# A change to a kernel

A Trainium2 kernel in raw Bass. Each change is traced through the code before it is run; then its result is given, and at the end why.

## The inputs

From the reference program:

~~~python
D_MODEL = 1024
BATCH = 1
SEQ = 256
DEPTH = 4
N_MIXERS = 4
HEAD_DIM = 64
RMS_EPS = 1e-6
NEG_INF = -1e30
TINY = 1e-30
Q_BLOCK = 128
A_HEADS = D_MODEL // HEAD_DIM
A_KV_HEADS = A_HEADS // 4
A_GROUP = A_HEADS // A_KV_HEADS
A_CMP_BLOCK = 32
A_CMP_STRIDE = 16
A_CMP_HIDDEN = 4 * HEAD_DIM
A_SEL_BLOCK = 64
A_SEL_TOPK = 16
A_WINDOW = 512
A_Q_BLOCK = 64
A_FORCE_BONUS = 1e3
A_SPLITS = (A_HEADS * HEAD_DIM,) + (A_KV_HEADS * HEAD_DIM,) * 6 + (3 * A_HEADS, D_MODEL)
A_IN = sum(A_SPLITS)
B_HEADS = D_MODEL // (2 * HEAD_DIM)
B_IN = 4 * D_MODEL
C_PATTERNS = ((128, 1), (512, 4), (2048, 16))
C_GROUPS = 3
C_HEADS = 4
C_V_DIM = D_MODEL // C_HEADS
C_Q_BLOCK = 64
C_IN = 2 * C_GROUPS * C_HEADS * HEAD_DIM + 2 * D_MODEL
D_HEADS = D_MODEL // HEAD_DIM
D_IN = 4 * D_MODEL
DEPTH_2 = 1
GRID_W = 64
NA_HEADS = 8
NA_HEAD_DIM = 64
NA_WIN_ROWS_MAX = 8
NA_WIN_COLS = 16
NA_WIDTH = NA_HEADS * NA_HEAD_DIM
MLA_HEADS = 8
MLA_Q_RANK = 256
MLA_KV_RANK = 128
MLA_NOPE_DIM = 64
def setup_inputs(seed=0):
    out = dict(first_inputs(seed))
    for name, value in second_inputs(seed + 1).items():
        if name != "x":
            out[name + "_2"] = value
    return out
def setup_inputs(seed=0):
    import zlib
    import numpy as np
    out = dict(_drawn_inputs(seed))
    spreads = {}
    factors = {'a_cmp_pos_k': 3.764,
     'b_lambda': 3.749,
     'b_sub_gain': 3.378,
     'b_ada_2': 4.562,
     'g_norm1_2': 8.0,
     'w_in_2': 3.036,
     'g_na_q_2': 8.0,
     'g_na_k_2': 8.0,
     'na_rpb_2': 8.0,
     'g_q_lat_2': 8.0,
     'w_uq_2': 8.0,
     'g_kv_lat_2': 8.0,
     'w_ukv_2': 4.933,
     'g_mla_q_2': 8.0,
     'g_mla_k_2': 8.0,
     'w_proj_na_2': 4.07,
     'w_proj_mla_2': 4.943,
     'w_out_2': 3.256,
     'g_norm2_2': 32.714,
     'e_bias_2': 12.843}
    for name, (base, spread) in spreads.items():
        noise = np.random.default_rng([zlib.crc32(name.encode()), seed]).standard_normal(out[name].shape)
        drawn = base * np.exp(spread * noise) if base else spread * noise
        out[name] = jnp.asarray(drawn.astype(out[name].dtype))
    for name, factor in factors.items():
        out[name] = (out[name] * factor).astype(out[name].dtype)
    return out
~~~

## The kernel

This version passes the check below. Parts that the changes do not touch are left out, as marked.

~~~python
import math
import numpy as np
import concourse.bass as bass
from concourse import mybir
from contextlib import ExitStack
S, D, P, T = 256, 1024, 128, 2
DC = D // P
HD = 64
RING = 3
SLOT = 4096
N_CMP, CMP_L, CMP_ST = 15, 32, 16
A_COLS = dict(q=0, kc=1024, vc=1280, ks=1536, vs=1792, kw=2048, vw=2304, gl=2560, z=2608)
# ... lines 13 to 21 left out
for _n, _w in (("pre", 4 * DC), ("g1", DC), ("g2", DC), ("c", DC), ("naq", 1), ("nak", 1), ("qlat", 2),
# ... lines 23 to 58 left out
    before = (p < q).astype(np.float32)
# ... lines 60 to 72 left out
def build(nc, A, out):
# ... lines 74 to 80 left out
    with ctx:
        def sb(name, *shape, dt=f32, stack=ctx):
            return stack.enter_context(nc.sbuf_tensor(name, [shape[0], int(np.prod(shape[1:]))], dt))
# ... lines 84 to 89 left out
        u_ = sb("u", P, T * D)
        V_ = sb("V", P, T * D)
        mod = sb("mod", P, 6 * D)
        w2_ = sb("w2", P, 4 * 64)
# ... lines 94 to 99 left out
        with ExitStack() as layers:
            uT_ = sb("uT", P, DC * S, stack=layers)
# ... lines 102 to 107 left out
            z_ = sb("z", P, T * D, stack=layers)
            gpost = sb("gpost", P, D, stack=layers)
        with ExitStack() as projections:
            uTl_ = sb("input_low", P, DC * S, dt=f32r, stack=projections)
            uTh_ = sb("input_high", P, DC * S, dt=f32r, stack=projections)
# ... lines 113 to 115 left out
        sb("over_uT", P, DC * S)
# ... lines 117 to 133 left out
        u = u_[:, :].rearrange("p (t n) -> p t n", t=T)
# ... lines 135 to 137 left out
        z = z_[:, :].rearrange("p (t n) -> p t n", t=T)
# ... lines 139 to 141 left out
        w2 = w2_[:, :].rearrange("p (v c n) -> p v c n", v=2, c=2)
        def small(a, n):
            return sm[:, a:a + n]
        ssq, lnv, rstd = small(0, 16), small(16, 16), small(32, 16)
# ... lines 146 to 172 left out
        o_done = sem("o_done")
        dch, ach, pch, pech = sem("dve_chain"), sem("act_chain"), sem("pool_chain"), sem("pe_chain")
        s_sq = sem("ready_for_rstd")
        s_rstd = sem("act_result")
        s_ms, s_hs, s_root = sem("mean_squares_ready"), sem("head_squares_ready"), sem("inverse_roots_ready")
        s_u = sem("u_ready")
        s_uT = sem("uT_ready")
        s_qkv = sem("qkv_ready")
# ... lines 181 to 243 left out
            def up(self, name, by=1):
                self.n[name] = self.n.get(name, 0) + by
                return self.n[name]
# ... lines 247 to 254 left out
            def link(self, ins):
                self.tick(ins)
                self.own()
# ... lines 258 to 273 left out
        UA, UB, UC, UN, UM = [], [], [], [], []
        for br in range(2):
            for hp in range(8):
                UA.append([head(QK[64 * i:64 * i + 64, hp, :], QK[64 * i:64 * i + 64, 8 + 4 * br + hp // 2, :],
                                16 + 16 * br + 2 * hp + i, (256 * br + 64 * (hp // 2), 64), 2 * hp + i) for i in range(2)])
        for hh in range(8):
            UB.append([head(QK[64 * i:64 * i + 64, hh, :], QK[64 * i:64 * i + 64, 8 + hh, :],
                            2 * hh + i, (128 * hh, 128), 2 * hh + i) for i in range(2)])
        for x in (0, 2, 4, 1, 3, 5):
            UC.append([head(QK[64 * i:64 * i + 64, x, :], QK[64 * i:64 * i + 64, 6 + x, :],
                            2 * x + i, (256 * ((2 * x + i) % 4), 256), 2 * x + i) for i in range(2)])
        for x in range(4):
            UN.append([head(QK[64 * i:64 * i + 64, x, :], QK[64 * i:64 * i + 64, 4 + x, :],
# ... lines 287 to 338 left out
        def cols(ap, a, n):
            return [(0, 8 * n, ap[:, a:a + n].rearrange("(c p) n -> p c n", p=P), n)]
        aw, bw, cw, dw, ew = A["a_w_in"][0], A["b_w_in"][0], A["c_w_in"][0], A["d_w_in"][0], A["w_in_2"][0]
        MOD = [cols(A["w_ada_2"][0], 512 * j, 512) for j in range(12)]
        LA = [cols(aw, c, n) for c, n in ((1024, 512), (0, 512), (512, 512), (2608, 512), (2560, 48), (3120, 512), (1536, 512), (2048, 512))]
        LA_CMP = [[(0, SLOT, A["a_cmp_w1_k"][0].rearrange("(c p) n -> p c n", p=P), 256)]]
        LB = [cols(bw, 512 * j, 512) for j in (6, 7, 4, 0, 1, 2, 3, 5)]
        LC = [cols(cw, 512 * j, 512) for j in (5, 6, 3, 0, 1, 2, 4)]
        LD = [cols(dw, 512 * j, 512) for j in (6, 7, 4, 0, 1, 2, 3, 5)]
        LE = [cols(ew, 1536, 416)] + [cols(ew, 512 * j, 512) for j in range(3)] + [cols(ew, 1952 + 512 * j, 512) for j in range(4)]
        LE_UP = [[(0, 1536, A["w_uq_2"][0].rearrange("(c p) n -> p c n", p=P), 768),
                  (1536, 1024, A["w_ukv_2"][0].rearrange("(c p) n -> p c n", p=P), 1024)]]
        LE_PROJ = [[(0, SLOT, A[n][0].rearrange("(c p) n -> p c n", p=P), 1024)] for n in ("w_proj_na_2", "w_proj_mla_2")]
        def outw(ap):
            return [cols(ap, 512 * j, 512) for j in range(2)]
# ... lines 354 to 364 stand in the diff
            return stream
        def closing(w_out):
            a, b = outw(w_out)
# ... lines 368 to 383 stand in the diff
        STREAM += [(None, 1, 0)]
# ... lines 385 to 393 stand in the diff
        SPLITS, at, fills, loaded = [], 0, 0, [0] * RING
        for loads, f, _ in STREAM:
            fills += f
            if loads is not None:
                loaded[at % RING] += 16 * len(loads)
                if any(loads is x for x in LA + LB + LC + LD + LE):
                    SPLITS.append((at % RING, loaded[at % RING], fills, loads[0][1]))
                at += 1
        FIRST = [sum(len(x) for x in (LA, LB, LC, LD)[:i]) for i in range(5)]
        GAINS = [lambda k, i=i: (pc("pre", i * DC + k), None) for i in range(4)] + [lambda k: (gs[:, k:k + 1], modc[:, k:k + 1])]
        block = ctx.enter_context(nc.Block())
        @block.sync
        def _(sp):
            sp.dma_start(h[:, :, :], A["x"][0].rearrange("(t p) n -> p t n", p=P)).then_inc(s_h, 16)
            n, fills, done_at, halves = 0, 0, [], 0
            for loads, f, ahead in STREAM:
                fills += f
                if loads is None:
# ... lines 412 to 415 left out
                if loads is LE[1]:
# ... lines 417 to 428 left out
                halves += ahead is HALF
                done_at.append((s_oa, halves) if ahead is HALF else (acc_done, fills + ahead))
# ... lines 431 to 474 left out
        def _(pe):
# ... lines 476 to 510 left out
            CH = [(128 * k, 128) for k in range(DC)]
            def tile_transposes(src, releaser="td"):
                for t in range(T):
                    pe.wait_ge(s_u, c.up("u"))
                    for k in range(0, DC, 4):
# ... lines 516 to 521 left out
            def mm_T(bank, w2_, col, n=256):
                for f in range(n // 128):
                    k = 0
                    for d in range(DC):
                        for y, x in PARTS:
                            last = nc.tensor.matmul(bank[:, 256 * f:256 * f + 256],
                                                    w2_[x][:, d, col + 128 * f:col + 128 * f + 128], in2[y][:, d, :],
                                                    start=(k == 0), stop=(k == 3 * DC - 1))
                            k += 1
                return last
            def mm_P(out_, w2_, t, col, n):
                k = 0
                for d in range(DC):
                    for x, y in PARTS:
                        last = nc.tensor.matmul(out_, in2[x][:, d, 128 * t:128 * t + 128], w2_[y][:, d, col:col + n],
                                                start=(k == 0), stop=(k == 3 * DC - 1))
                        k += 1
                return last
            def mm_R(out_, w, t, col, n, lhs=None, kc=DC):
                for d in range(kc):
                    last = nc.tensor.matmul(out_, uT[:, (lhs or 0) + d, 128 * t:128 * t + 128], w[:, d, col:col + n],
# ... lines 543 to 558 left out
                else:
                    mm_P(a[:, 0:n], w, 0, 0, n)
                    last = mm_P(b[:, 0:n], w, 1, 0, n)
                last.then_inc(acc_done, 1)
            def norm_in():
                for t in tile_transposes(u):
                    pass
                pe.wait_ge(s_uT, c.up("uT", 2))
            def one_tile(src, t):
                for k in range(0, DC, 4):
                    b = tr("td")
                    for j in range(4):
                        last = nc.tensor.transpose(b[:, 128 * j:128 * j + 128], src[:, t, 128 * (k + j):128 * (k + j) + 128], ident[:, :])
                    last.then_inc(tr_done, 1)
            def split_block(n):
                i = c.w % RING
# ... lines 575 to 583 stand in the diff
                        last = nc.tensor.matmul(out_, in2[x][:, d, 128 * t:128 * t + 128], w2_[y][:, d, 0:n],
                                                start=(k == 0), stop=(k == 3 * DC - 1))
                        k += 1
                return last
            def opening(n=512, n_=512):
                lows, w = split_block(n)
# ... lines 590 to 600 stand in the diff
            def modulation():
                w = slot()[:, :].rearrange("p (c n) -> p c n", n=512)
                a, _b = acc("d")
                for d in range(DC):
                    g = 32 * (d % 4)
                    last = nc.tensor.matmul(a[g:g + 32, :], last_bc(siluc[:, d:d + 1], 32)[:, 0, :], w[:, d, :],
                                            start=(d < 4), stop=(d >= 4))
                last.then_inc(acc_done, 1)
            def scores(un, nk0, releaser="d"):
                a, b = acc(releaser)
                for x, bk in ((un[0], a), (un[1], b)):
                    nc.tensor.matmul(bk[:, 0:256], x["q"][:, 128:256], x["k"][:, 0:256], start=True, stop=True)
                    last = nc.tensor.matmul(bk[:, 256:256 + nk0], x["q"][:, 0:128], x["k"][:, 0:nk0],
                                            start=True, stop=True)
                last.then_inc(acc_done, 1)
            def head_values(blocks, x, buf, dv, ready):
# ... lines 617 to 625 left out
            def attention(units, blocks, dv, last_block, more_at, mods_after=()):
                nk0 = 128 if blocks is CAUSAL else 256
                probs = probs_causal if blocks is CAUSAL else probs_full
                pe.wait_ge(s_qkv, c.up("qkv"))
                ready = {}
                def unit_scores(un):
                    scores(un, nk0, "a" if un[0]["b"] is None else "d")
                def probs_T(n):
                    pe.wait_ge(s_p, c.up("p"))
                    for i in range(2):
                        at = c.tr % 2
                        b = tr("ta" if on_act(n, i) else "td")
                        for k, (qt, kb) in enumerate(blocks):
                            last = nc.tensor.transpose(b[:, 128 * k:128 * k + 128],
                                                       probs[:, n % 2, qt, i, 128 * kb:128 * kb + 128], ident[:, :])
                        last.then_inc(tr_done, 1)
                        ready[n, i] = prev["tr", at]
# ... lines 643 to 654 stand in the diff
                    probs_T(n)
                    if n >= 1:
                        values(n - 1, units[n - 1])
                values(len(units) - 1, units[-1])
            def joint_attention(mods_after):
                pe.wait_ge(s_qkv, c.up("qkv"))
                ready = {}
                def probs_T(h):
                    pe.wait_ge(s_add, h + 1)
                    c.up("p")
                    at = c.tr % 2
                    b = tr("ta")
                    for k, (qt, kb) in enumerate(CAUSAL):
                        x = (0 if qt else 256) + 128 * kb
                        last = nc.tensor.transpose(b[:, 128 * k:128 * k + 128], Pj[h // 2][0][:, h % 2, x:x + 128], ident[:, :])
                    last.then_inc(tr_done, 1)
                    ready[h] = prev["tr", at]
                scores(UC[0], 128)
                proj("RR")
                pe.wait_ge(s_qkv, c.up("qkv"))
                for n in range(6):
                    if n + 1 < 6:
                        scores(UC[n + 1], 128)
                    if n in mods_after:
                        modulation()
                pe.wait_ge(s_qkv, c.up("qkv"))
# ... lines 681 to 685 left out
            def project_out(src):
                w = [slot()[:, :].rearrange("p (c n) -> p c n", n=512) for _ in range(2)]
                for t in range(T):
                    pe.wait_ge(s_u, c.up("u"))
                    one_tile(src, t)
                for t in range(T):
# ... lines 692 to 698 left out
                    for d in range(DC):
                        if d == DC // 2:
                            pe.wait_ge(s_u, c.up("u"))
                            one_tile(u, 0)
                        last = nc.tensor.matmul(b[:, :], uT[:, d, 128 * t:128 * t + 128], w[1][:, d, :],
                                                start=(d == 0), stop=(d == DC - 1))
                    last.then_inc(acc_done, 1)
            def columns():
                a, _b = acc("d")
                for k, base in enumerate((0, D, 3 * D, 4 * D)):
                    for d in range(DC):
# ... lines 710 to 777 left out
            attention(UA, CAUSAL, 64, "TR", (8,), MODS_A)
# ... lines 779 to 782 left out
            attention(UB, CAUSAL, 128, "RR", (1, 4), MODS_B)
# ... lines 784 to 787 left out
            joint_attention(MODS_C)
# ... lines 789 to 793 left out
            pe.wait_ge(s_qkv, c.up("qkv", 3))
# ... lines 795 to 847 left out
            pe.wait_ge(s_u, c.up("u"))
# ... lines 849 to 871 left out
            pe.wait_ge(s_u, c.up("u"))
# ... lines 873 to 877 left out
            attention(UN + UM, FULL, 64, "RR", (4,))
# ... lines 879 to 901 left out
            pe.wait_ge(s_u, c.up("u"))
            one_tile(u, 1)
# ... lines 904 to 909 left out
            def shared_gate_up(t, chunks):
                for d in chunks:
                    last = nc.tensor.matmul(banks[t][:, :], uT[:, d, 128 * t:128 * t + 128], shg[:, d, :],
                                            start=(d == 0), stop=(d == DC - 1))
                if d == DC - 1:
# ... lines 915 to 923 left out
            def gate_up(j, b, chunks):
                for d in chunks:
                    for i in range(2):
                        last = nc.tensor.matmul(hid_bank[CAP * i:CAP * i + CAP, :], xg[:, d, 128 * j + CAP * i:128 * j + CAP * i + CAP],
                                                guv[b][i][:, d, :], start=(d == 0), stop=(d == DC - 1))
                if d == DC // 2 - 1:
                    last.then_inc(gu_free[0], 1)
                if d == DC - 1:
# ... lines 932 to 956 left out
            shared_gate_up(0, range(DC))
# ... lines 958 to 968 left out
            shared_gate_up(1, range(DC // 2))
# ... lines 970 to 975 left out
            shared_gate_up(1, range(DC // 2, DC))
# ... lines 977 to 1004 left out
            def step(g, j, b, loads, iteration, first=False):
# ... lines 1006 to 1010 left out
                gate_up(j, b, range(2, DC // 2))
                pe.wait_ge(gu_in[b][1], loads * 32)
                gate_up(j, b, range(DC // 2, DC))
# ... lines 1014 to 1044 left out
        def _(act):
# ... lines 1046 to 1056 left out
            def funcs(kind, *args):
                act.wait_ge(s_sq, c.up("sq"))
                kind(*args)
            def do_exp(dst, src, scale):
                nc.scalar.activation(dst, src, ACT.Exp, scale=scale).then_inc(s_rstd, 1)
            def do_sigmoid(dst, src, scale=1.0):
# ... lines 1063 to 1066 left out
            def opening_square(t, scratch=QK_):
                act.wait_ge(s_sq, c.up("sq"))
# ... lines 1069 to 1073 left out
            def input_high(layer, t):
                for k in range(0, DC, 4):
# ... lines 1076 to 1078 left out
                    for j in range(4):
                        x, y = in2[0][:, k + j, 128 * t:128 * t + 128], b[:, 128 * j:128 * j + 128]
                        gain, shift = GAINS[layer](k + j)
                        last = nc.scalar.activation(x, y, ACT.Copy, scale=gain) if shift is None else \
# ... lines 1083 to 1104 left out
            def z_silu(n):
                w_high(3)
                funcs(do_sigmoid, u[:, :, :], z[:, :, :])
# ... lines 1108 to 1112 left out
            def attention(units, blocks, load=None, at=0, after=None):
                nb = 128 * len(blocks)
                probs = probs_causal if blocks is CAUSAL else probs_full
                def exps(n, un):
                    act.wait_ge(s_mx, c.up("mx"))
                    job = un[0]["job"]
                    pair = (acc_M + n - len(UN)) % 2
                    for qt in (1, 0):
                        nk = 256 if (qt or blocks is FULL) else 128
                        for i in range(2):
                            x = probs[:, n % 2, qt, i, 0:nk]
                            y = x if un[0]["b"] is not None else banks[2 * pair + i][:, 256 - 256 * qt:512 - 256 * qt]
                            last = nc.scalar.activation(x, y, ACT.Exp, bias=nm[:, qt, job + i:job + i + 1],
                                                        scale=-1.0 if blocks is CAUSAL else 1.0, accum_out=rs[:, qt, job + i:job + i + 1])
                    last.then_inc(s_p, 1)
                    c.up("p")
                    if un[0]["b"] is None:
                        act.wait_ge(s_p, c.n["p"])
                        act.sem_inc(free["a", pair], 1)
# ... lines 1132 to 1139 left out
                exps(0, units[0])
                for n in range(len(units)):
                    if load is not None and n == at:
                        load()
                    evac(n)
                    if n + 1 < len(units):
                        exps(n + 1, units[n + 1])
                    if after is not None:
                        after(n)
# ... lines 1149 to 1174 left out
            def conditioning():
                funcs(do_sigmoid, siluc[:, 0:8], siluc[:, 8:16])
                act.wait_ge(s_sq, c.up("sq"))
                me.link(nc.scalar.activation(sinr, sinr, ACT.Sin))
                nc.scalar.activation(cosr, cosr, ACT.Sin).then_inc(s_rstd, 1)
            for t in range(T):
                opening_square(t)
            act.wait_ge(s_const, 32)
            input_high(0, 0)
            w_high()
            input_high(0, 1)
            late_consts()
            gp(0)
            w_high(4)
            funcs(do_sigmoid, gelu_t[0:124, :], gelu_t[0:124, :], 1.5957691216057308)
            w_high(2)
            funcs(do_sigmoid, gate[:, :, 0:48], gate[:, :, 0:48])
            conditioning()
            w_high()
            for qt in range(2):
                funcs(do_exp, pc_[:, qt, :, 0:15], pc_[:, qt, :, 0:15], 1.0)
            funcs(do_sigmoid, u[:, :, :], z[:, :, :])
            c.tr += 3
            c.o += 4
            def load_mod():
                act.wait_ge(s_mz, 1)
                act.dma_start(mod[0:1, :], A["b_ada_2"]).then_inc(s_row, 16)
            attention(UA, CAUSAL, load_mod, 3)
            next_layer(0)
            z_silu(len(LB))
            gp(1)
            funcs(do_exp, lamc[:, 0:2], lamc[:, 0:2], 1.0)
            o_before = c.o
            def squares_behind(n):
                if n >= 2:
                    sub_squares([n - 2], o_before)
            attention(UB, CAUSAL, after=squares_behind)
            sub_squares([6, 7], o_before)
            act.wait_ge(s_sub, 16)
            next_layer(1)
            z_silu(len(LC))
# ... lines 1216 to 1237 left out
            funcs(do_sigmoid, z[:, :, :], z[:, :, :])
            funcs(do_sigmoid, u[:, :, 0:512], u[:, :, 0:512])
            c.tr += 14
            attention(UN + UM, FULL)
            funcs(do_sigmoid, u[:, :, 512:1024], u[:, :, 512:1024])
# ... lines 1243 to 1248 left out
            act.wait_ge(s_sq, c.up("sq"))
# ... lines 1250 to 1291 left out
        def _(pool):
# ... lines 1293 to 1303 left out
            def tile_roots(tiles=range(T)):
                for t in tiles:
# ... lines 1306 to 1308 left out
                    nc.gpsimd.tensor_tensor(rstd[:, x], lnv[:, x], powc, ALU.pow).then_inc(s_root, 1)
            def head_roots(*parts):
# ... lines 1311 to 1315 left out
                nc.gpsimd.tensor_tensor(rstd[:, a:a + n], lnv[:, a:a + n], last_bc(powc[:, 0], n), ALU.pow).then_inc(s_root, 1)
# ... lines 1317 to 1325 left out
            for first, n, seen in ((0, 6, 12), (8, 6, 12), (6, 2, 14), (14, 2, 16)):
                pool.wait_ge(s_sub, seen)
                me.link(nc.gpsimd.tensor_scalar(lnv[:, first:first + n], ssq[:, first:first + n], 1.0 / 128, EPS, ALU.mult, ALU.add))
                nc.gpsimd.tensor_tensor(rstd[:, first:first + n], lnv[:, first:first + n], last_bc(powc[:, 0], n), ALU.pow)\
# ... lines 1330 to 1353 left out
        def _(dve):
# ... lines 1355 to 1366 left out
            def act_does():
                dve.wait_ge(s_rstd, c.up("rstd"))
            def roots():
                dve.wait_ge(s_root, c.up("root"))
            def tr_in(dst, n, gains):
                for k in range(0, n, 2):
                    dve.wait_ge(tr_done, c.tr + 1)
                    b = banks[4 + c.tr % 2]
                    for j in range(min(2, n - k)):
                        w, s1, s2, op = gains(k + j)
                        last = v.tensor_scalar(dst[0:w, k + j, :], b[0:w, 256 * j:256 * j + 256], s1, s2, ALU.mult, op) \
                            if s2 is not None else v.tensor_scalar(dst[0:w, k + j, :], b[0:w, 256 * j:256 * j + 256], s1, None, ALU.mult)
# ... lines 1379 to 1384 left out
            def uT_ready():
                tr_own()
                dve.sem_inc(s_uT, 1)
            def tile_in(dst, t, gains=None, ready=uT_ready):
                for k in range(0, DC, 4):
                    dve.wait_ge(tr_done, c.tr + 1)
                    b = banks[4 + c.tr % 2]
                    if gains is None:
                        last = v.tensor_copy(dst[:, k:k + 4, 128 * t:128 * t + 128], b.rearrange("p (j s) -> p j s", j=4))
                    else:
                        for j in range(4):
                            _w, s1, s2, op = gains(k + j)
                            x, y = dst[:, k + j, 128 * t:128 * t + 128], b[:, 128 * j:128 * j + 128]
                            last = v.tensor_scalar(x, y, s1, s2, ALU.mult, op) if s2 is not None else \
# ... lines 1399 to 1413 left out
            def next_low():
                if c.n["split"] not in FIRST[1:] + [len(SPLITS)]:
                    w_low()
            def plain(k):
                return P, 1.0, None, None
            def norm_out(t):
                roots()
                v.tensor_scalar(u[:, t, :], h[:, t, :], rstd[:, t:t + 1], None, ALU.mult).then_inc(s_u, 1)
            def input_low(layer, t):
                for k in range(0, DC, 4):
# ... lines 1424 to 1426 left out
                    for j in range(4):
                        gain, shift = GAINS[layer](k + j)
                        if shift is None:
# ... lines 1430 to 1436 left out
                    if shift is not None:
# ... lines 1438 to 1440 left out
                if shift is None:
# ... lines 1442 to 1444 left out
                dve.sem_inc(s_uT, 1)
            def evac(dst0, dst1, n=512, scale=None):
                a, b, f = acc_in()
                for dst, x in ((dst0, a), (dst1, b)):
                    last = v.tensor_copy(dst, x[:, 0:n]) if scale is None else \
                        v.tensor_scalar(dst, x[:, 0:n], scale, None, ALU.mult)
                last.then_inc(f, 1)
                next_low()
            def flat(ap):
                return ap.rearrange("p a b -> p (a b)")
            def silu_z():
                own_acc()
                dve.sem_inc(s_sq, 1)
            def silu_end():
                act_does()
                link(v.tensor_tensor(z_[:, :], z_[:, :], u_[:, :], ALU.mult))
# ... lines 1461 to 1477 left out
            def attention(units, blocks, put, over, last_block, mods_after=()):
                nb = 128 * len(blocks)
                probs = probs_causal if blocks is CAUSAL else probs_full
                def soft(n, un):
                    if c.tr > 0:
                        dve.wait_ge(tr_done, c.tr)
                    job, bi = un[0]["job"], un[0]["b"]
                    if bi is None:
                        c.acc += 1
                        dve.wait_ge(acc_done, c.acc)
                        pair = acc_pair().rearrange("p (i k) -> p i k", i=2)
                        v.tensor_reduce(nm[:, 1, job:job + 2], pair[:, :, 0:256], AX.X, ALU.max, negate=True)
                        v.tensor_reduce(nm[:, 0, job:job + 2], pair[:, :, 256:512], AX.X, ALU.max, negate=True).then_inc(s_mx, 1)
                        return
                    a, b, f = acc_in()
                    if blocks is CAUSAL:
                        scores_max(acc_pair(), lambda qt, i: probs[:, n % 2, qt, i, 0:256 if qt else 128], bi, job).then_inc(f, 1)
                        own_acc()
                        dve.sem_inc(s_mx, 1)
                        return
                    pair = acc_pair().rearrange("p (i k) -> p i k", i=2)
                    d1, d0 = probs[:, n % 2, 1, :, :], probs[:, n % 2, 0, :, :]
                    for x, y, qt in ((d1, pair[:, :, 0:256], 1), (d0, pair[:, :, 256:512], 0)):
                        for i in range(2):
                            r3 = na_bias[qt][:, bi + i, :].rearrange("p (r c) -> p r c", c=64)
                            rev = bass.AP(r3.tensor, r3.offset + 63, [r3.ap[0], [64, 4], [-1, 64]])
                            last = v.tensor_tensor(x[:, i, :].rearrange("p (r c) -> p r c", c=64),
                                                   y[:, i, :].rearrange("p (r c) -> p r c", c=64), rev, ALU.add)
                    last.then_inc(f, 1)
                    own_acc()
                    v.tensor_reduce(nm[:, 1, job:job + 2], d1, AX.X, ALU.max, negate=True)
                    v.tensor_reduce(nm[:, 0, job:job + 2], d0, AX.X, ALU.max, negate=True).then_inc(s_mx, 1)
                def probs_T(n):
                    if not on_act(n, 1):
                        dve.wait_ge(tr_done, c.tr + 2)
                        i = (c.tr + 1) % 2
                        v.tensor_copy(probsT[:, 2 * (n % 2) + 1, 0:nb], banks[4 + i][:, 0:nb]).then_inc(free["td", i], 1)
                        c.up(("td", i))
                    c.tr += 2
                def coefficients(un):
                    job = un[0]["job"]
                    dve.wait_ge(s_p, c.up("p"))
                    x = cf[:, :, job:job + 2]
                    link(v.reciprocal(x, rs[:, :, job:job + 2]))
                    if over is not None:
                        tick(v.tensor_tensor(x, x, over(job), ALU.mult))
                def values(un):
                    own()
# ... lines 1526 to 1534 stand in the diff
                    probs_T(n)
                    if n >= 1:
                        coefficients(units[n - 1])
                        values(units[n - 1])
                coefficients(units[-1])
                if blocks is CAUSAL:
                    dve.sem_inc(s_attn, 1)
                values(units[-1])
                own_o()
            def joint_attention(mods_after):
                def soft(n):
                    a, b, f = acc_in()
                    hp, g = n // 3, n % 3
                    scores_max(acc_pair(), lambda qt, i: Pj[hp][g][:, i, 0:256] if qt else Pj[hp][g][:, i, 256:384],
                               UC[n][0]["b"], UC[n][0]["job"]).then_inc(f, 1)
                    if g == 2:
                        own_acc()
                        v.tensor_reduce(top[:, :, 2 * hp:2 * hp + 2], nm_j[:, :, 2 * hp:2 * hp + 2, :], AX.X, ALU.min).then_inc(s_mx, 1)
                soft(0)
                last_values()
                for n in range(6):
                    if n + 1 < 6:
                        soft(n + 1)
                    if n in mods_after:
                        mods(1)
                dve.sem_inc(s_attn, 1)
# ... lines 1561 to 1580 left out
            def mods(n):
# ... lines 1582 to 1587 left out
            def project_out(i, combine=None):
                for t in range(T):
                    if combine is not None:
                        combine(t)
                    dve.sem_inc(s_u, 1)
# ... lines 1593 to 1596 left out
                for t in range(T):
# ... lines 1598 to 1600 left out
                    v.scalar_tensor_tensor(u[:, t, :], psum[:, 1024 * pair:1024 * pair + 1024], rstd[:, t:t + 1],
                                           gpost[:, :], ALU.mult, ALU.mult).then_inc(f, 1)
                    own_acc()
                    v.tensor_tensor(h[:, t, :], h[:, t, :], u[:, t, :], ALU.add).then_inc(s_sq, 1)
# ... lines 1605 to 1610 left out
            def head_sums(x, nh, width, tmp=QK_):
# ... lines 1612 to 1616 left out
                dve.sem_inc(s_hs, 1)
            def head_scale(x, nh, width):
                roots()
                for t in range(T):
                    xt = x[:, t, 0:nh * width].rearrange("p (a b) -> p a b", a=nh)
                    tick(v.tensor_tensor(xt, xt, last_bc(rstd[:, nh * t:nh * t + nh], width), ALU.mult))
# ... lines 1623 to 1629 left out
            for _ in range(T):
                dve.sem_inc(s_sq, 1)
            def conditioning():
                cpar = par[:, PC["c"][0]:PC["c"][1]]
                dve.wait_ge(s_cc, 16)
                v.tensor_copy(siluc[:, 8:16], cpar).then_inc(s_sq, 1)
                act_does()
                link(v.tensor_tensor(siluc[:, 0:8], siluc[:, 0:8], cpar, ALU.mult))
                dve.sem_inc(s_u, 1)
# ... lines 1639 to 1650 left out
                for dst, shift in ((sinr, 0.0), (cosr, 0.25)):
                    link(v.tensor_scalar(turn, ang, 1.0 / two_pi, shift, ALU.mult, ALU.add))
                    link(v.tensor_scalar(turn, turn, magic, None, ALU.add))
                    link(v.tensor_scalar(turn, turn, magic, None, ALU.subtract))
                    link(v.scalar_tensor_tensor(dst, turn, -c1, ang, ALU.mult, ALU.add))
                    link(v.scalar_tensor_tensor(dst, turn, -c2, dst, ALU.mult, ALU.add))
                    link(v.scalar_tensor_tensor(dst, turn, -c3, dst, ALU.mult, ALU.add))
                    if shift:
                        link(v.tensor_scalar(dst, dst, math.pi / 2, None, ALU.add))
                    link(v.tensor_scalar(dst, dst, 3.1415925, -3.1415925, ALU.min, ALU.max))
                dve.sem_inc(s_sq, 1)
                act_does()
            for t in range(T):
                norm_out(t)
            input_low(0, 0)
# ... lines 1666 to 1672 stand in the diff
                    for r2 in range(2):
# ... lines 1674 to 1680 stand in the diff
                for r in range(2):
                    v.tensor_copy(Xc[0:64, vi, r:r + 3:2, :], y[64 * r:64 * r + 64, :, :])
                    last = v.tensor_copy(Xc[64:128, vi, r:r + 3:2, 0:255], y[64 * r:64 * r + 64, :, 1:256])
            last.then_inc(f, 1)
            own_acc()
            next_low()
            for vi, n in enumerate(("posk", "posv")):
                x = Xc[:, vi, :, :]
                shifted = bass.AP(x.tensor, x.offset, [x.ap[0], [2, 16], [256, 4], [16, 15]])
                p_ = par[:, PC[n][0]:PC[n][0] + 16]
                at = bass.AP(p_.tensor, p_.offset, [p_.ap[0], [1, 16], [0, 4], [0, 15]])
                last = v.tensor_tensor(Xp[:, vi, :, :].rearrange("p l (g n) -> p l g n", g=4), shifted, at, ALU.add)
            last.then_inc(s_xp, 1)
            for j in range(2):
                evac(flat(QK[:, 4 * j:4 * j + 2, :]), flat(QK[:, 4 * j + 2:4 * j + 4, :]), scale=0.125)
# ... lines 1696 to 1703 left out
            v.tensor_tensor(gt, gt, gx, ALU.mult).then_inc(s_sq, 1)
# ... lines 1705 to 1710 left out
                .then_inc(free["td", k], 1)
            c.up(("td", k))
            c.tr += 1
            evac(gate[:, 0, 0:48], gate[:, 1, 0:48], n=48)
            own_acc()
            dve.sem_inc(s_sq, 1)
            a, b, f = acc_in()
            dve.wait_ge(s_id, 3)
            for r in range(2):
                v.tensor_copy(kcT[64 * r:64 * r + 64, 0:60], a[0:64, 0:60])
            for r in range(4):
                last = v.tensor_copy(vd[32 * r:32 * r + 15, :, 64 * r:64 * r + 64], b[0:15, 0:256].rearrange("p (g n) -> p g n", g=4))
            last.then_inc(f, 1)
            own_acc()
            dve.sem_inc(s_hid, 1)
            act_does()
            conditioning()
            evac(z[:, 0, 512:1024], z[:, 1, 512:1024])
            a, b, f = acc_in()
            cbias = cc("cbias").rearrange("p (t h n) -> p t h n", t=2, n=15)
            cmask = cc("cmask").rearrange("p (t n) -> p t n", t=2)
            for t in range(T):
                for r, bk in ((0, a), (1, b)):
                    last = v.tensor_tensor(pc_[:, t, r:16:2, 0:15],
                                           bk[:, 128 * t:128 * t + 128].rearrange("p (h n) -> p h n", n=16)[:, :, 0:15],
                                           cbias[:, t, r:16:2, :], ALU.add)
            last.then_inc(f, 1)
            own_acc()
            for t in range(T):
                link(v.tensor_reduce(ssq, pc_[:, t, :, 0:15], AX.X, ALU.max))
                v.tensor_tensor(pc_[:, t, :, 0:15], pc_[:, t, :, 0:15], last_bc(ssq, 15), ALU.subtract).then_inc(s_sq, 1)
                act_does()
                link(v.tensor_tensor(pc_[:, t, :, 0:15], pc_[:, t, :, 0:15], mid_bc(cmask[:, t, :], 16), ALU.mult))
                link(v.tensor_reduce(ssq, pc_[:, t, :, 0:15], AX.X, ALU.add))
                link(v.tensor_scalar(ssq, ssq, 1e-30, None, ALU.max))
                link(v.reciprocal(ssq, ssq))
                link(v.tensor_tensor(pc_[:, t, :, 0:15], pc_[:, t, :, 0:15], last_bc(ssq, 15), ALU.mult))
            dve.sem_inc(s_hid, 1)
            dve.sem_inc(s_sq, 1)
            for k in range(2):
                dve.wait_ge(tr_done, c.tr + 1)
                i = c.tr % 2
# ... lines 1753 to 1762 stand in the diff
                                       bank.rearrange("p (t j d) -> p t j d", t=2, j=4), last_bc(gate[:, :, 4 * g:4 * g + 4], 64), ALU.mult)
            def put_A(x, bank):
                hh = x["job"] % 16
                if x["job"] < 32:
                    dve.wait_ge(*written[hh // 4])
                else:
                    dve.wait_ge(free["o", hh % 2], c.n["o", hh % 2] - 8)
                for t in range(T):
                    y = u[:, t, 64 * hh:64 * hh + 64]
                    last = v.scalar_tensor_tensor(y, bank[:, 64 * t:64 * t + 64], cf[:, t, x["job"]:x["job"] + 1], y, ALU.mult, ALU.add)
# ... lines 1773 to 1778 stand in the diff
                own_acc()
                dve.sem_inc(s_qkv, 1)
            attention(UA, CAUSAL, put_A, lambda job: gate[:, :, job:job + 2], second_branch, MODS_A)
            def combine_A(t):
                link(v.tensor_tensor(u[:, t, :], u[:, t, :], z[:, t, :], ALU.mult))
            project_out(0, combine_A)
            def qkv(blocks, nq, early, after_silu=None):
                for j in range(2):
                    evac(z[:, 0, 512 * j:512 * j + 512], z[:, 1, 512 * j:512 * j + 512])
                silu_z()
                evac(V[:, 0, 0:512], V[:, 1, 0:512])
                for j in range(blocks):
                    a, b, f = acc_in()
                    for x, t0 in ((a, 4 * j), (b, 4 * j + 2)):
                        for y in range(2):
# ... lines 1794 to 1796 left out
                    if j in (early, blocks - 1):
                        own_acc()
                        dve.sem_inc(s_qkv, 1)
                    next_low()
                    if j == 0:
                        silu_end()
                        if after_silu is not None:
                            after_silu()
            def last_values():
                evac(V[:, 0, 512:1024], V[:, 1, 512:1024])
                own_acc()
                dve.sem_inc(s_qkv, 1)
            lam_init = 0.8 - 0.6 * math.exp(-0.3 * 1)
            def lambdas():
                dve.wait_ge(s_lam, 32)
                link(v.scalar_tensor_tensor(z_[:, :].rearrange("p (a d) -> p a d", d=128), z_[:, :].rearrange("p (a d) -> p a d", d=128),
# ... lines 1813 to 1816 left out
                dve.sem_inc(s_sq, 1)
            qkv(4, 8, 2, lambdas)
# ... lines 1819 to 1833 left out
            attention(UB, CAUSAL, put_B, lambda job: mid_bc(lamc[:, 4:6], 2), last_values_B, MODS_B)
            roots()
            roots()
            def combine_B(t):
                for heads in (range(6), range(6, 8)):
                    if heads[0] == 6:
                        roots()
                    for hh in heads:
                        y, k = slice(128 * hh, 128 * hh + 128), 8 * t + hh
                        tick(v.scalar_tensor_tensor(u[:, t, y], u[:, t, y], rstd[:, k:k + 1], z[:, t, y], ALU.mult, ALU.mult))
                own()
            project_out(1, combine_B)
            qkv(3, 6, 1)
            dve.wait_ge(s_bias, 3)
            joint_attention(MODS_C)
            project_out(2)
            qkv(4, 8, 2)
# ... lines 1851 to 1881 left out
            dve.sem_inc(s_attn, 1)
# ... lines 1883 to 1907 left out
            dve.sem_inc(s_hs, 1)
            evac(NQ[:, 0, :], NQ[:, 1, :])
            roots()
            for a, n, at in ((0, 256, 0), (256, 128, 2)):
                for t in range(T):
                    tick(v.tensor_scalar(LAT[:, t, a:a + n], LAT[:, t, a:a + n], rstd[:, at + t:at + t + 1], None, ALU.mult))
            own()
            dve.sem_inc(s_u, 1)
# ... lines 1916 to 1951 left out
            dve.sem_inc(s_sq, 1)
            head_scale(MK, 8, 96)
            dve.sem_inc(s_u, 1)
# ... lines 1955 to 1957 left out
            dve.sem_inc(s_qkv, 1)
            evac(u[:, 0, 0:512], u[:, 1, 0:512])
            own_acc()
            dve.sem_inc(s_sq, 1)
# ... lines 1962 to 1964 left out
            dve.sem_inc(s_qkv, 1)
            def second_gate():
                evac(u[:, 0, 512:1024], u[:, 1, 512:1024])
                own_acc()
                dve.sem_inc(s_sq, 1)
# ... lines 1970 to 1974 left out
            attention(UN + UM, FULL, put_E, None, second_gate)
            dve.sem_inc(s_attn, 1)
            for t in range(T):
                dve.sem_inc(s_u, 1)
# ... lines 1979 to 1986 left out
            for t in range(T):
# ... lines 1988 to 1991 left out
                v.tensor_tensor(MG[:, t, :], MG[:, t, :], MG2[:, t, :], ALU.add).then_inc(s_u, 1)
            for t in range(T):
                tile_in(uT, t)
            for t in range(T):
# ... lines 1996 to 1999 left out
                v.tensor_tensor(h[:, t, :], h[:, t, :], u[:, t, :], ALU.add).then_inc(s_sq, 1)
                norm_out(t)
                tile_in(uT, t, lambda k: (P, gs[:, 8 + k:9 + k], modc[:, 16 + k:17 + k], ALU.add))
            dve.sem_inc(s_sq, 1)
# ... lines 2004 to 2041 left out
            dve.sem_inc(s_r1, 1)
# ... lines 2043 to 2056 left out
            dve.sem_inc(s_r2, 1)
# ... lines 2058 to 2073 left out
            dve.sem_inc(s_r2, 1)
# ... lines 2075 to 2078 left out
            dve.sem_inc(s_ty, 1)
# ... lines 2080 to 2148 left out
def kernel(**inputs):
# ... lines 2150 to 2158 left out
    put("pre", cols(f["norm_pre"].reshape(-1), 4 * DC))
    put("g1", cols(f["g_norm1_2"], DC))
    put("g2", cols(f["g_norm2_2"], DC))
    put("c", cols(f["c_2"], DC))
# ... lines 2163 to 2173 left out
    for n in ("sh", "exp"):
        given[n + "_gate_up"] = by_partition(np.concatenate([f[f"w_{n}_gate_2"][0], f[f"w_{n}_up_2"][0]], axis=-1))
        given[n + "_down"] = by_partition(f[f"w_{n}_down_2"][0])
# ... lines 2177 to 2188 left out
~~~

## The check

Each version is built for the chip and then run in the instruction-level simulator with its race detector on. The run must end, and the outputs must be finite and agree with the reference within bounds. A version can fail by a data race, a semaphore race, a deadlock, NaN or inf, wrong values, a read of memory that it has not written, or a refusal by the build. The simulator fills memory that was never written with NaN and refuses most reads of bytes that still belong to an earlier tile. The race detector takes semaphore waits and drains, with what follows from them, as order. Queue order serves between TensorE's matmuls and transposes, except in the row-tile case below; on another engine it does not order a compute instruction's write after an earlier compute instruction's read, whatever the distance. It also counts as data races, when nothing orders them, two engines on one PSUM bank and 32-partition quadrant, reads included; two matmuls from different row tiles of one tiling mode into one bank and quadrant; and two Pool instructions in which different Q7 cores both read or both write the same 16 partitions, the cores being counted from each operand's start partition. A wait on an engine's compute instruction covers its earlier compute instructions. Most reads of SBUF or PSUM bytes last written under another tensor's name are refused, padding included.

## Change 1, to the kernel above

~~~diff
--- before.py
+++ after.py
@@ -354,11 +354,11 @@
         def one(loads, fills=1):
             return [(w, fills, 0) for w in loads]
         HALF = None
-        def with_mods(units, after, mods):
+        def with_mods(units, after, mods, early=2):
             blocks = iter(MOD[mods:mods + len(after)])
             stream = []
             for n in range(units):
-                if n + 1 < units:
+                if early <= n + 1 < units:
                     stream.append((None, 1, 0))
                 if n in after:
                     stream.append((next(blocks), 1, 0))
@@ -368,16 +368,16 @@
             return [(a, 0, HALF), (b, 2, 0)]
         def fills_of(stream):
             return sum(f for _, f, _ in stream)
-        FIRST_SCORES = [(None, 1, 0)]
+        FIRST_SCORES, FIRST_TWO = [(None, 1, 0)], [(None, 2, 0)]
         MODS_A, MODS_B, MODS_C = (4, 6, 8, 10, 12, 14), (0, 2, 4, 6), (2, 4)
         STREAM = one(LA[0:3]) + one(LA_CMP) + one(LA[3:5]) + [(None, 1, 0)]
-        STREAM += one(LA[5:6]) + [(None, 1, 0)] + one(LA[6:7]) + FIRST_SCORES + one(LA[7:]) + with_mods(len(UA), MODS_A, 0)
+        STREAM += one(LA[5:6]) + [(None, 1, 0)] + one(LA[6:7]) + FIRST_TWO + one(LA[7:]) + with_mods(len(UA), MODS_A, 0)
         acc_out = [fills_of(STREAM)]
         STREAM += closing(A["a_w_out"][0])
-        STREAM += one(LB[:-1]) + FIRST_SCORES + one(LB[-1:]) + with_mods(len(UB), MODS_B, 6)
+        STREAM += one(LB[:-1]) + FIRST_TWO + one(LB[-1:]) + with_mods(len(UB), MODS_B, 6)
         acc_out.append(fills_of(STREAM))
         STREAM += closing(A["b_w_out"][0])
-        STREAM += one(LC[:-1]) + FIRST_SCORES + one(LC[-1:]) + with_mods(len(UC), MODS_C, 10)
+        STREAM += one(LC[:-1]) + FIRST_SCORES + one(LC[-1:]) + with_mods(len(UC), MODS_C, 10, 1)
         acc_out.append(fills_of(STREAM))
         STREAM += closing(A["c_w_out"][0])
         STREAM += one(LD)
@@ -385,9 +385,9 @@
         acc_before_D = fills_of(STREAM)
         acc_out.append(fills_of(STREAM))
         STREAM += closing(A["d_w_out"][0])
-        STREAM += one(LE[0:4]) + [(None, 2, 0)] + one(LE_UP, 4) + one(LE[4:7]) + FIRST_SCORES + one(LE[7:])
-        acc_M = fills_of(STREAM) + len(UN) - 1
-        STREAM += [(None, 7, 0)] + one(LE_PROJ, 2)
+        STREAM += one(LE[0:4]) + [(None, 2, 0)] + one(LE_UP, 4) + one(LE[4:7]) + FIRST_TWO + one(LE[7:])
+        acc_M = fills_of(STREAM) + len(UN) - 2
+        STREAM += [(None, 6, 0)] + one(LE_PROJ, 2)
         a_, b_ = outw(A["w_out_2"][0])
         STREAM += [(a_, 0, HALF), (b_, 2, 0)]
         acc_router = fills_of(STREAM)
@@ -575,9 +575,11 @@
                 slot()
                 m = c.up("split")
                 return 2 * m, [x[:, 0:8 * n].rearrange("p (c n) -> p c n", n=n) for x in (w_hi[(m - 1) % 2], w_lo[i])]
-            def half_P(out_, w2_, t, n, lows=None):
+            def half_P(out_, w2_, t, n, lows=None, midway=None):
                 k = 0
                 for d in range(DC):
+                    if midway is not None and d == DC // 2:
+                        midway()
                     if lows is not None and d % 4 == 0:
                         pe.wait_ge(s_wl, lows - (d == 0))
                     for x, y in PARTS:
@@ -590,11 +592,12 @@
                 pe.wait_ge(s_uT, c.up("uT"))
                 a0, b0 = acc("d")
                 half_P(a0[:, 0:n], w, 0, n, lows)
-                pe.wait_ge(s_u, c.up("u"))
-                one_tile(u, 1)
+                def second_tile():
+                    pe.wait_ge(s_u, c.up("u"))
+                    one_tile(u, 1)
                 lows, w_ = split_block(n_)
                 a1, b1 = acc("d")
-                half_P(a1[:, 0:n_], w_, 0, n_, lows)
+                half_P(a1[:, 0:n_], w_, 0, n_, lows, second_tile)
                 pe.wait_ge(s_uT, c.up("uT"))
                 half_P(b0[:, 0:n], w, 1, n).then_inc(acc_done, 1)
                 half_P(b1[:, 0:n_], w_, 1, n_).then_inc(acc_done, 1)
@@ -643,12 +646,15 @@
                 def values(n, un):
                     for i, x in enumerate(un):
                         head_values(blocks, x, 2 * (n % 2) + i, dv, ready[n, i])
-                unit_scores(units[0])
+                for n in range(2):
+                    if n in more_at:
+                        pe.wait_ge(s_qkv, c.up("qkv"))
+                    unit_scores(units[n])
                 proj(last_block)
                 for n in range(len(units)):
-                    if n + 1 in more_at:
+                    if n >= 1 and n + 1 in more_at:
                         pe.wait_ge(s_qkv, c.up("qkv"))
-                    if n + 1 < len(units):
+                    if 2 <= n + 1 < len(units):
                         unit_scores(units[n + 1])
                     if n in mods_after:
                         modulation()
@@ -1526,9 +1532,10 @@
                     for x in un:
                         o_in(put, x)
                 soft(0, units[0])
+                soft(1, units[1])
                 last_block()
                 for n in range(len(units)):
-                    if n + 1 < len(units):
+                    if 2 <= n + 1 < len(units):
                         soft(n + 1, units[n + 1])
                     if n in mods_after:
                         mods(1)
@@ -1666,7 +1673,7 @@
             w_low()
             input_low(0, 1)
             w_low()
-            def keys_values(br):
+            def keys_values(br, low=True):
                 a, b, f = acc_in()
                 y = a[:, :].rearrange("p (f s) -> p f s", f=2)
                 for r in range(2):
@@ -1674,7 +1681,8 @@
                         g0 = 8 + 4 * br + r
                         v.tensor_copy(QK[64 * r2:64 * r2 + 64, g0:g0 + 3:2, :], y[64 * r:64 * r + 64, :, :])
                 v.tensor_copy(V[:, :, 256 * br:256 * br + 256], b[:, :].rearrange("p (t n) -> p t n", t=2)).then_inc(f, 1)
-                next_low()
+                if low:
+                    next_low()
             a, b, f = acc_in()
             for vi, bk in ((0, a), (1, b)):
                 y = bk[:, :].rearrange("p (f s) -> p f s", f=2)
@@ -1753,10 +1761,9 @@
                 v.tensor_copy(flat(pcT[:, 4 * k:4 * k + 4, :]), banks[4 + i][:, :]).then_inc(free["td", i], 1)
                 c.up(("td", i))
                 c.tr += 1
-            keys_values(0)
+            keys_values(0, low=False)
             own_acc()
             dve.sem_inc(s_qkv, 1)
-            silu_end()
             written = {}
             def put_compressed(g, bank):
                 return v.tensor_tensor(u[:, :, 256 * g:256 * g + 256].rearrange("p t (j d) -> p t j d", j=4),
@@ -1773,6 +1780,9 @@
                 return last
             for g in range(4):
                 written[g] = o_in(put_compressed, g)
+                if g == 1:
+                    next_low()
+            silu_end()
             dve.wait_ge(s_bias, 1)
             def second_branch():
                 keys_values(1)
~~~

### Trace

1. The hunks, in order.
 - `with_mods` gains `early=2`, which drops the stream entry for the score fill of unit 1. `FIRST_TWO` counts two score fills before the last block for A, B and E; C keeps `FIRST_SCORES` and passes `1`. `acc_M` becomes fills + len(UN) - 2, and `(None, 7, 0)` becomes 6.
 - `half_P` gains `midway`; `opening` runs `one_tile(u, 1)` halfway through its second block.
 - PE `attention`: units 0 and 1 are scored before `proj(last_block)`.
 - DVE `attention`: `soft(1)` moves before `last_block()`.
 - `keys_values` gains `low`, with False for branch 0. `next_low()` moves to after g == 1 of the compressed outputs, and `silu_end()` moves from before that loop to after it. Buffers: u, z, V, QK; semaphores s_rstd, s_qkv, s_wl.

2. Do the fill counts still agree? For A, the old order is score 0 (1), LA[7] (1), then scores 1..15 through `with_mods`. The new order is 2, 1, then scores 2..15, where n = 0 gives n + 1 = 1, which is below 2 and so skipped. Both total 17 plus six modulation fills. For UB, n = 0 is in MODS_B, so the stream runs score 0, score 1, LB[7], mod, score 2. PE does the same: two `unit_scores`, `proj`, then `modulation()` at n = 0 with no score. DVE runs soft(0), soft(1), `last_block()`, `mods(1)`. The three orders agree.

3. `acc_M`: let X be the old fill total through LE[7]. The old value is X + 4 - 1 = X + 3. The new total is X + 1, and X + 1 + 4 - 2 = X + 3. The parity in `pair = (acc_M + n - len(UN)) % 2` is unchanged. Eight units less two leave 6 fills, which matches `(None, 6, 0)`.

4. Can the accumulator pairs deadlock? Score 0 takes pair x and score 1 takes pair 1 - x, then `proj` needs pair x freed. DVE frees it in `soft(0)`, which depends on neither proj nor score 1. `soft(1)` frees the other pair before `last_block()` waits for its fill. Both first units carry a bias in A and B, and the UM units, which ACT frees, begin at n = 4. No cycle shows here.

5. The s_qkv waits. UB has more_at (1, 4). PE takes the initial wait, then one more at n = 1 before scoring unit 1. DVE's `qkv(4, 8, 2)` increments at j = 2 and at j = 3, both before its `attention`, so PE's second wait is met without the last block. In the main loop `n >= 1` prevents a repeat at n = 0; at n = 3, 4 is in more_at, which takes the third increment. UA waits at 8 and UN+UM at 4, each once, as before.

6. Is probs slot 1 safe to write early? `soft(1)` runs with the same c.tr as before, because `probs_T(0)` has not yet advanced it; `dve.wait_ge(tr_done, c.tr)` covers earlier transposes. Whether slot 1 shares bytes with the projection inputs lies in left-out allocation lines, so that remains unsettled.

7. `opening`: at d = 4, `second_tile` waits on s_u and transposes into the tr banks, in the middle of an open accumulation in a1. The transposes go to banks 4 and 5 while the accumulators are banks 0 to 3, so a `first_mm` clear there cannot touch a1's bits; the Trainium skill's PSUM page confines the clear to the written bank. In layer 0 DVE performs `norm_out` for both tiles before `input_low(0, 0)`.

8. `next_low` under g == 1: w_low of any remaining A block is issued before soft(0), soft(1) and `last_block()`. PE needs s_wl for an A block only in `proj`. The order holds whether this call is active or a no-op.

9. `silu_end()` was placed before the compressed loop. What did it protect? Its lines are `act_does()`, which waits on s_rstd, then `v.tensor_tensor(z_[:, :], z_[:, :], u_[:, :], ALU.mult)`. The operand u_ holds what ACT wrote with `funcs(do_sigmoid, u[:, :, :], z[:, :, :])`, the entry that follows the two pc_ exps. The name `u` is `u_[:, :].rearrange(...)`, the same bytes.
 `put_compressed` writes `u[:, :, 256 * g:256 * g + 256]` for g = 0..3. Together these cover all 1024 columns of both tiles, so all of u.

10. Trace by hand. DVE finishes the compressed softmax, increments s_hid and then s_sq; the latter starts ACT's sigmoid of z into u, 2048 elements per partition. DVE then copies pcT twice, runs `keys_values(0, low=False)`, `own_acc()`, `sem_inc(s_qkv)`, and enters the loop. At g = 0 it writes u columns 0 to 255. Formerly `act_does()` stood between the sigmoid's s_rstd increment and this write. Now that wait comes after g = 3.

11. Could another wait carry the order from ACT? The pcT copies wait on tr_done, whose PE transposes need DVE's pc_. `keys_values` waits on acc_done. `o_in`'s body is left out, but it takes PE's value matmuls, which consume pcT and vd, both made by DVE. ACT only bumps `c.tr += 3; c.o += 4` there and runs no copy. ACT's last `w_high()` precedes the pc_ exps, so a wait on it at g == 1 would not cover the sigmoid, and g = 0 is written before that. No printed line orders ACT's write of u before DVE's put_compressed. This is a write-write race between two engines on SBUF.

12. Even with lucky timing the values break. If the sigmoid lands first, the compressed outputs overwrite it, and `silu_end` computes z × compressed output instead of z × sigmoid(z). If it lands later, it destroys the compressed part that put_A accumulates onto. Either way layer A's result is wrong.

13. Weighing. The counts, pairs and semaphores of the two-score change hold up. The moved `silu_end()` removes the only visible wait between the sigmoid's write of u and DVE's overwrite. The unordered write is met during the run, ahead of any comparison of outputs. The forecast is a data race on u between ACT's sigmoid and DVE's `put_compressed`, with wrong values behind it.

Verdict before the run: it fails with a data race (chance of passing: 3 in 100).

### Result

The version failed with a data race.

~~~text
RaceCondition: Single-core race (core 0)
WRITE(u) without proper synchronization with prior op WRITE(u) which is Activation instruction #50, but this WRITE is only synchronized with Activation instructions through #49.
Prior Instruction I-5661 : ACT Activation wait:S[ready_for_rstd]>=9 out=[dt.float32@u_set:[[2048, 128], [1, 2048]]] in=[dt.float32@z_set:[[2048, 128], [1, 2048]], 0, 1, 0] func=ActivationFunctionType.Sigmoid  update:S[act_result]++1
Current Instruction I-6854 : DVE TensorTensor wait:S[o_done]>=1 out=[dt.float32@u_set:[[2048, 128], [1024, 2], [1, 256]]] in=[dt.float32@psum_set+3072:[[4096, 128], [1, 512]], dt.float32@small_set+352:[[1120, 128], [66, 2], [1, 4], [0, 64]]] op=AluOpType.mult  update:S[o0_free]++1
~~~

## Trying a fix

Steps 9 to 11 found this fault: Activation #50 (I-5661) is the sigmoid writing `u`, and I-6854 is `put_compressed`, which waits only on `o_done` and is ordered through #49. `silu_end()`, with its `s_rstd` wait and its read of `u_`, must precede the loop; `next_low()` can stay at `g == 1`.

~~~diff
--- before.py
+++ after.py
@@ -1765,4 +1765,5 @@
             own_acc()
             dve.sem_inc(s_qkv, 1)
+            silu_end()
             written = {}
             def put_compressed(g, bank):
@@ -1783,5 +1784,4 @@
                 if g == 1:
                     next_low()
-            silu_end()
             dve.wait_ge(s_bias, 1)
             def second_branch():
~~~

The `s_rstd` wait again stands before the first write of `u`, and the product is taken while `u` still holds the sigmoid. The counts of fills and waits do not change. The main risk is a hidden fault in `opening`: `second_tile` now follows a wait for the second block's lows, and if DVE's left-out lines make them after the second tile's inputs, the run deadlocks. Slot 1 of `probs` is a smaller risk. Chance of passing: 72 in 100.

The patched version passed the check.

The run confirms that the wait and the multiply belong before `put_compressed`, and that `next_low()` can stay at g == 1; the patched version was not run on a chip. The patch cures the fault and gives up only the late `silu_end()`, so the compressed outputs again wait for the sigmoid. The deadlock that the forecast feared in `opening`, a doubt about left-out lines, did not occur, nor did trouble with slot 1 of `probs`.

## Why change 1 failed

The deciding rule is the check's: of two engines, only waits and drains, with what follows from them, order the accesses. In the kernel before the change, the s_rstd wait in `silu_end()` stood ahead of the loop, and the linked multiply consumed the sigmoid's result there.

A chip would be harmed. The Trainium skill's architecture page calls unsynchronised access by independent engines a real hazard. Even if the sigmoid finished first, `silu_end` would read compressed output as the gate factor (not run).

The trace in hindsight. The forecast was right, and steps 9 to 11 decided it; they hold. The message confirms the pair, the engines and g = 0. Recounted: 17 fills for A besides six modulations, X + 3 for `acc_M`, s_qkv increments at j = 2 and 3, and eight `w_high` blocks before the pc_ exps. Step 6 left the bytes of the early probs slot open, and step 7 did not ask whether the lows of the second block wait for the second tile. The patched version keeps both the early `soft(1)` and the `second_tile` midway, so its pass settles these doubts for the simulator. Steps 3 and 4 lean on the left-out UM list, and step 11 on the left-out body of `o_in`. Step 12's second fault, wrong values from the late multiply, is absent from the patched version, which multiplies before the loop.

To carry over. When a call that both waits for another engine and consumes a scratch buffer is moved later, check every access to that buffer that it now passes: a read or a write may lose its only ordering, and after a write the consumer may read the new contents.
